# A change to a kernel

A Trainium2 kernel in raw Bass. Each change is traced through the code before it is run; then its result is given, and at the end why.

## The inputs

From the reference program:

~~~python
D_MODEL = 1024
BATCH = 1
SEQ = 512
DEPTH = 1
DEC_BATCH = 8
DEC_SEQ = 4
PAST_LEN = 1024
PAGE_SIZE = 128
HEAD_DIM = 64
FOX_HEADS = 8
DSW_HEADS = 8
FOX_W = FOX_HEADS * HEAD_DIM
DSW_W = DSW_HEADS * HEAD_DIM
DSW_WINDOWS = (128, 512, 2048)
DSW_DILATIONS = (1, 4, 16)
DSW_TAPS = DSW_WINDOWS[0] // DSW_DILATIONS[0] + 1
DSW_MAX_WINDOW = max(DSW_WINDOWS)
FFN_HIDDEN = ((8 * D_MODEL + 3 * 256 - 1) // (3 * 256)) * 256
Q_BLOCK = 128
ROPE_THETA = 10000.0
RMS_EPS = 1e-6
SCALE = HEAD_DIM ** -0.5
FORGET_BIAS_BASE = 2.0
IN_SIZES = (FOX_W, FOX_W, FOX_W, FOX_HEADS, DSW_W, DSW_W, DSW_W, D_MODEL, D_MODEL)
IN_COLS = sum(IN_SIZES)
kernel_name = "fox_dilated_window_hybrid_step"
_drawn_inputs = setup_inputs
def setup_inputs(seed: int = 0) -> dict:
    key = jax.random.key(seed)
    ks = iter(jax.random.split(key, 32))
    f32 = jnp.float32
    def nrm(shape, scale=1.0):
        return scale * jax.random.normal(next(ks), shape, f32)
    n_pages = PAST_LEN // PAGE_SIZE
    n_phys = (5 * DEC_BATCH * n_pages + 3) // 4
    win = min(DSW_MAX_WINDOW, PAST_LEN)
    inp = {}
    inp["x_prompt"] = nrm((BATCH, SEQ, D_MODEL))
    inp["x_sample"] = nrm((DEC_BATCH, DEC_SEQ, D_MODEL))
    inp["cache_k_fox"] = nrm((DEPTH, n_phys, PAGE_SIZE, FOX_HEADS, HEAD_DIM))
    inp["cache_v_fox"] = nrm((DEPTH, n_phys, PAGE_SIZE, FOX_HEADS, HEAD_DIM))
    inp["cache_logf_fox"] = jax.nn.log_sigmoid(
        FORGET_BIAS_BASE + 2.0 * jax.random.uniform(next(ks), (DEPTH, n_phys, PAGE_SIZE, FOX_HEADS), f32)
        + nrm((DEPTH, n_phys, PAGE_SIZE, FOX_HEADS), 0.5))
    inp["state_k_dsw"] = nrm((DEPTH, DEC_BATCH, win, DSW_HEADS, HEAD_DIM))
    inp["state_v_dsw"] = nrm((DEPTH, DEC_BATCH, win, DSW_HEADS, HEAD_DIM))
    inp["page_table"] = jax.random.permutation(next(ks), n_phys)[:DEC_BATCH * n_pages].reshape(
        DEC_BATCH, n_pages).astype(jnp.int32)
    inp["norm1_g"] = 1.0 + nrm((DEPTH, D_MODEL), 0.02)
    inp["w_in"] = nrm((DEPTH, D_MODEL, IN_COLS), D_MODEL ** -0.5)
    inp["b_f"] = FORGET_BIAS_BASE + 2.0 * jax.random.uniform(next(ks), (DEPTH, FOX_HEADS), f32)
    inp["q_norm_fox"] = 1.0 + nrm((DEPTH, HEAD_DIM), 0.02)
    inp["k_norm_fox"] = 1.0 + nrm((DEPTH, HEAD_DIM), 0.02)
    inp["q_norm_dsw"] = 1.0 + nrm((DEPTH, HEAD_DIM), 0.02)
    inp["k_norm_dsw"] = 1.0 + nrm((DEPTH, HEAD_DIM), 0.02)
    inp["w_o_fox"] = nrm((DEPTH, FOX_W, D_MODEL), FOX_W ** -0.5)
    inp["w_o_dsw"] = nrm((DEPTH, DSW_W, D_MODEL), DSW_W ** -0.5)
    inp["w_out"] = nrm((DEPTH, D_MODEL, D_MODEL), D_MODEL ** -0.5)
    inp["norm2_g"] = 1.0 + nrm((DEPTH, D_MODEL), 0.02)
    inp["w_gate"] = nrm((DEPTH, D_MODEL, FFN_HIDDEN), D_MODEL ** -0.5)
    inp["w_up"] = nrm((DEPTH, D_MODEL, FFN_HIDDEN), D_MODEL ** -0.5)
    inp["w_down"] = nrm((DEPTH, FFN_HIDDEN, D_MODEL), FFN_HIDDEN ** -0.5)
    return inp
def setup_inputs(seed=0):
    import zlib
    import numpy as np
    out = dict(_drawn_inputs(seed))
    spreads = {}
    factors = {'cache_logf_fox': 3.939,
     'norm1_g': 2.825,
     'q_norm_fox': 8.0,
     'k_norm_fox': 2.821,
     'q_norm_dsw': 8.0,
     'k_norm_dsw': 3.01,
     'norm2_g': 3.91}
    for name, (base, spread) in spreads.items():
        noise = np.random.default_rng([zlib.crc32(name.encode()), seed]).standard_normal(out[name].shape)
        drawn = base * np.exp(spread * noise) if base else spread * noise
        out[name] = __import__('jax').numpy.asarray(drawn.astype(out[name].dtype))
    for name, factor in factors.items():
        out[name] = (out[name] * factor).astype(out[name].dtype)
    return out
~~~

## The kernel

This version passes the check below. Parts that the changes do not touch are left out, as marked.

~~~python
import concourse.bass as bass
from concourse import mybir
from contextlib import ExitStack
D, TP, DB, DS = 1024, 512, 8, 4
TS = DB * DS
T = TP + TS
HALF = T // 2
KT = D // 128
HD, H = 64, 8
W = H * HD
NPAIR = W // 128
FFN, KF = 2816, 22
# ... lines 13 to 16 left out
PT_ = [128, 128, 128, 128, TS]
FOX, DSW = 0, 1
NCH = [NPG + 1, 6]
NALL = NCH[0] + NCH[1]
NKF = 3
KD = KF // 2
PASSES = ((0, 0), (0, 1), (1, 0))
COL_F, COL_G = 3 * W, 3 * W + H + 3 * W
BLOCKS = [W, 0, 3 * W + H + W, 3 * W + H, 2 * W, 3 * W + H + 2 * W]
C_ID, C_MEAN, C_ONE, C_TRI, C_NTRI, C_LC, C_COS, C_SIN, C_DM, C_FM = 0, 128, 256, 384, 512, 1408, 1920, 2240, 2560, 2584
C_END = 2588
def program(nc, x_prompt, x_sample, cache_k, cache_v, cache_lf, state_k, state_v, page_table, norm1_g, w_in, b_f,
# ... lines 29 to 34 left out
    with ctx:
        ctx.enter_context(nc.allow_non_contiguous_dma(reason="small parameter vectors"))
        names = set()
        def sem(name):
            return ctx.enter_context(nc.semaphore(name))
# ... lines 40 to 48 left out
        def put(shape, at=None, part=128):
            n = 1
            for s in shape:
                n *= s
            if at is None:
                at = cur[0]
                cur[0] += n + -n % 8
            assert at + n <= ARENA, (at, n)
            count[0] += 1
            return shaped(nc.alloc_sbuf_tensor_at(f"buffer{count[0]}", [part, n], f32, offset=arena_at + 4 * at)[:, :], shape)
        def put_r(name, shape, at):
            n = 1
            for s in shape:
                n *= s
            assert at + n <= ARENA, (at, n)
            t = nc.alloc_sbuf_tensor_at(name, [128, n], mybir.dt.float32r, offset=arena_at + 4 * at)
            return shaped(t[:, :], shape)
        cp = put([C_END + 4])
        ident = cp[:, C_ID:C_ID + 128]
        mean1 = cp[:, C_MEAN:C_MEAN + 128]
        ones = cp[:, C_ONE:C_ONE + 128]
        tri = cp[:, C_TRI:C_TRI + 128]
        ntri = cp[:, C_NTRI:C_NTRI + 896]
        logc = cp[:, C_LC:C_LC + 512]
        cosr = cp[:, C_COS:C_COS + 320].rearrange("p (t d) -> p t d", d=64)
        sinr = cp[:, C_SIN:C_SIN + 320].rearrange("p (t d) -> p t d", d=64)
        dmask = cp[:, C_DM:C_DM + 24].rearrange("p (c q) -> p c q", q=4)
        fmask = cp[:, C_FM:C_FM + 4]
        SEL = cur[0]
        sel = put([H, 128], part=8)
        onr = put([W], SEL)
        WDr = put([2, KD, 128], C_TRI)
        epsc = put([1])
        gains = put([4, HD])
        g1 = put([KT])
        g2 = put([KT])
# ... lines 85 to 90 stand in the diff
        lfa = put([5, H])
        negcT = put([TP], part=8)
        Qs = put([2, DB, NPAIR, 2, DS])
        mx = put([4, 1])
        mx2 = put([4, 1])
        negm = put([4, 1])
        rs = put([4, 1])
# ... lines 98 to 105 stand in the diff
        rows = put([4, 5, W], Z + 12288)
# ... lines 107 to 123 stand in the diff
        Vf = put([NCH[0], W], Z + 16896)
        Vd = put([NCH[1], W], Z + 21504)
        Kr = put([5, W], Z + 24576)
        Kx = put([4, W], Z + 2048)
        lfp = put([NCH[0], H], Z + 27136)
        cneg = put([NCH[0], H], Z + 27208)
        mp = put([128], Z + 27280)
        mcol = put([1], Z + 27408)
# ... lines 132 to 139 stand in the diff
        std2 = put([T], Z + 32256)
        tmpM = put([2, T], Z + 32800)
        Hhl = put_r("h_split", [2, KF, T], Z + 8192)
        sg = put([2, T], Z + 32128)
        tmpH = put([T], Z + 33216)
        WSD = put_r("wd_split", [2, 2, KD * 128], Z)
        yT = put([2, T], X2at)
        yst = put([2, 5, 128], X2at + 1088)
        bank = [ctx.enter_context(nc.psum_tensor(f"bank{i}", [128, 512], f32)) for i in range(8)]
# ... lines 149 to 154 left out
        xp_v = x_prompt[0].rearrange("(t p) n -> p t n", p=128)
        xs_v = x_sample.rearrange("b s n -> (b s) n")
        win_v = w_in[0].rearrange("(k p) n -> p k n", p=128)
# ... lines 158 to 163 left out
        lfs_v = lf_s[0]
        wof_v = [w[0].rearrange("(k p) n -> p k n", p=128) for w in (w_o_fox, w_o_dsw)]
        wx_v = w_out[0].rearrange("(k p) n -> p k n", p=128)
        wg_v = [w[0].rearrange("(k p) n -> p k n", p=128) for w in (w_gate, w_up)]
        wd_v = w_down[0].rearrange("(k p) n -> p k n", p=128)
# ... lines 169 to 183 stand in the diff
        st_k = sem("rows_stored")
        st_lf = sem("logf_stored")
        sts = sem("sample_rows_stored")
        cT_ps, cT_sb, cb_ps, cb_sb, nd_ok = sem("cT_in_psum"), sem("cT_ready"), sem("c_in_psum"), sem("negc_ready"), sem("ndiag_ready")
        Qs_ok = sem("Qs_ready")
        s_ps, s_mx, s_nm, p_ok, pt_ps, pt_a, pt_v, o_ps, r_ok, a_ok, at_ps, at_ok = [sem("pa_" + s) for s in (
            "scores", "max_step", "negmax", "probs", "probsT_psum", "probsT_act", "probsT_dve", "out_psum", "recip",
            "out_rows", "outT_psum", "outT_ready")]
        vf_in, l_in, vd_in = [sem(s) for s in ("vfox_in", "lfox_in", "vdsw_in")]
        k_in = [sem(f"keys_in{s}") for s in range(NKF + NCH[1])]
        w_in_ = [sem(f"w_in{s}") for s in range(4)]
        wh_ok, wl_ok, prod_ps, g_ok = sem("w_hi"), sem("w_lo"), sem("product_halves"), sem("gate_copied")
        cc_ps, cc_ok = sem("sc_in_psum"), sem("sc_ready")
        kt_ps, kt_a, kt_v, ktq = sem("skT_psum"), sem("skT_act"), sem("skT_dve"), sem("skT_used")
        sc_ps, s1_ok, mp_ok, mt_ps, m_col, dg_ok, mb_ps, sub_ok, sp_ok, sum_ok, so_ps, ri_ok, on_ok, ot_ps, sat_ok = [sem("sa_" + n) for n in (
            "scores", "biased", "chunk_max", "max_T", "max", "max_diag", "max_bc", "shifted", "probs", "sums", "outputs", "recip", "rows", "rows_T", "outT")]
        cpy = sem("state_copied")
        sg_ok, tg_ok, mt_ok, mh_ok, m_ok = sem("gates_sigmoid"), sem("merge_step"), sem("m_whole"), sem("m_hi"), sem("m_ready")
        h_ok = sem("h_ready")
        sil_ok, gm_ok, ht_ok, hh_ok, hid_ok = sem("ffn_sigmoid"), sem("ffn_gate_mul"), sem("hidden_whole"), sem("hidden_hi"), sem("hidden_ready")
        wd_in = [sem(f"wd_in{s}") for s in range(2)]
# ... lines 205 to 225 stand in the diff
            for n in range(12):
                blk, kh = n // 2, n % 2
# ... lines 228 to 235 stand in the diff
            ring = lambda s: WR[:, s].rearrange("p (k n) -> p k n", n=128)
            def pages(b, first):
                page = [sp.value_load(ptab[0:1, ds(b * NPG + n, 1)], min_val=0, max_val=n_phys - 1) for n in range(NPG)]
                if not first:
                    sp.wait_ge(cc_ps, b)
# ... lines 241 to 245 left out
                sp.dma_start(ring(0), win_v[:, :, ds(COL_G + b * 256, 128)]).then_inc(w_in_[0], 32)
                def keys(ch, src, rows=128):
                    sp.dma_start(key_rows(ch)[0:rows], src).then_inc(k_in[key_slot(ch)], 16)
                for ch in range(NCH[0]):
                    if not (first and ch < NKF):
                        sp.wait_ge(kt_ps, b * NALL + (ch - NKF + 1 if ch >= NKF else ch - 8))
# ... lines 252 to 255 left out
                for n in range(4):
                    if not first:
                        sp.wait_ge(kt_ps, b * NALL - NCH[1] + n + 1)
                    keys(NCH[0] + n, sk_v[ds(b, 1), 512 + 128 * n:640 + 128 * n].rearrange("a g n -> (a g) n"))
                if not first:
                    sp.wait_ge(kt_ps, b * NALL)
# ... lines 262 to 265 left out
                sp.dma_start(ring(1), win_v[:, :, ds(COL_G + b * 256 + 128, 128)]).then_inc(w_in_[1], 32)
# ... lines 267 to 280 left out
            for m in range(8):
                if m < 2:
                    sp.wait_ge(wl_ok, 16 + m - 1)
                elif m < 4:
                    sp.wait_ge(kt_ps, DB * NALL)
# ... lines 286 to 296 left out
            sp.wait_ge(sat_ok, 4 * DB)
            for b in range(5, DB):
                shift(b)
            for n in range(16):
                m, kh = n // 2, n % 2
                if n >= 2:
                    sp.wait_ge(dl_ok, n - 1)
                sp.dma_start(WDr[:, kh], wd_v[:, KD * kh:KD * kh + KD, m * 128:(m + 1) * 128]).then_inc(wd_in[kh], 16)
            sp.wait_ge(cpy, 16 * 2 * DB)
            sp.wait_ge(st_k, 16 * 4)
            sp.wait_ge(st_lf, 16)
            sp.wait_ge(sts, 16 * 5)
        @block.gpsimd
        def _(pool):
            nc.gpsimd.memset(epsc, EPS).then_inc(eps_ok, 1)
# ... lines 312 to 317 stand in the diff
            for blk, out_p, out_s in ((0, kfp_v, kfs_v), (2, kdp_v, kds_v)):
                pool.wait_ge(row_ok, 5 * blk + 5)
                pool.dma_start(out_p, rows[:, blk, 0:4, :]).then_inc(st_k, 16)
                if blk == 0:
                    pool.dma_start(out_s.rearrange("b s n -> (b s) n"), rows[0:TS, blk, 4, :]).then_inc(sts, 16)
                else:
                    pool.dma_start(out_s[:, PAST - DS:PAST, :], rows[0:TS, blk, 4, :]).then_inc(sts, 16)
            for k, out_p, out_s in ((0, vfp_v, vfs_v), (1, vdp_v, vds_v)):
                pool.wait_ge(z_used, 5 * (4 + k) + 5)
                pool.dma_start(out_p, vrows[:, 0:4, k * W:(k + 1) * W]).then_inc(st_k, 16)
                if k == 0:
                    pool.dma_start(out_s.rearrange("b s n -> (b s) n"), vrows[0:TS, 4, k * W:(k + 1) * W]).then_inc(sts, 16)
                else:
                    pool.dma_start(out_s[:, PAST - DS:PAST, :], vrows[0:TS, 4, k * W:(k + 1) * W]).then_inc(sts, 16)
# ... lines 332 to 334 left out
            for k in range(2):
                for j in range(2):
                    nc.gpsimd.tensor_copy(Qs[64 * j:64 * j + 64, k, :, :, j, :],
                                          qkT[64 * j:64 * j + 64, 8 + 4 * k:12 + 4 * k, TP:T].rearrange("p c (b q) -> p b c q", q=DS)).then_inc(Qs_ok, 1)
            pool.wait_ge(Qs_ok, 4)
            for h in range(H):
                pool.wait_ge(cb_sb, h + 1)
                nc.gpsimd.tensor_tensor(ndiag[:, h], negc[:, h].rearrange("p (c n) -> p c n", n=128),
                                        tri.rearrange("p (a n) -> p a n", a=1).to_broadcast([128, 4, 128]), ALU.add).then_inc(nd_ok, 1)
            pool.wait_ge(at_ok, 32)
            nc.gpsimd.memset(mp, 0.0).then_inc(z_init, 1)
            nc.gpsimd.memset(onr, 0.0).then_inc(z_init, 1)
            for t in (Vf, lfp):
# ... lines 348 to 361 stand in the diff
                    nc.scalar.activation(dst[:, hf * HALF:(hf + 1) * HALF], bank[6 + hf][:, 0:HALF], ACT.Sqrt, bias=epsc).then_inc(ok, 1)
            def hi(dst, src, whole, n, done):
                act.wait_ge(whole, n)
                nc.scalar.copy(dst, src).then_inc(done, 1)
            def wq_hi(n):
                act.wait_ge(wq_in[n % 2], 16 * (n // 2) + 16)
# ... lines 368 to 392 stand in the diff
                    nc.scalar.activation(sq[0:P, t % 2, 0:W], rows[0:P, blk, t, :], ACT.Square).then_inc(zs_ok, 1)
                wq_hi(2 * blk + 3)
                act.wait_ge(zs_sum, 5 * blk + 5)
                nc.scalar.activation(ssum[:, blk], ssum[:, blk], ACT.Sqrt, bias=epsc, scale=1.0 / HD).then_inc(zs_std, 1)
# ... lines 397 to 409 stand in the diff
            nc.scalar.copy(negcT[0:8], bank[6][0:8, :]).then_inc(cT_sb, 1)
            for u in range(0, 16, 2):
                blk, c = u // 4, u % 4
                dst = qkT[:, 8 * (blk % 2) + 4 * (blk // 2) + c]
                sc = 1.0 if blk % 2 == 0 else HD ** -0.5
                act.wait_ge(tr_ps, u + 1)
                b0 = 2 * (u % 3)
                nc.scalar.activation(dst[:, 0:TP], bank[b0][:, :], ACT.Copy, scale=sc)
                nc.scalar.activation(dst[:, TP:T], bank[b0 + 1][:, 0:TS], ACT.Copy, scale=sc).then_inc(tr_a, 1)
            act.wait_ge(st_k, 16 * 4)
            act.wait_ge(sts, 16 * 5)
            for h in range(H):
                act.wait_ge(cb_ps, h + 1)
                nc.scalar.copy(negc[:, h], bank[6 + h % 2][:, :]).then_inc(cb_sb, 1)
            def outT(p, i):
                n = 4 * p + i
                act.wait_ge(at_ps, n + 1)
                nc.scalar.copy(AT[:, p // 4, p % 4, i * 128:(i + 1) * 128],
                               bank[6 + i % 2][:, 0:128]).then_inc(at_ok, 1)
            def step(p, u, first=False, last=False):
                if not last:
# ... lines 431 to 433 left out
                    nc.scalar.activation(PP[:, u % 2, 0:N], PP[:, u % 2, 0:N], ACT.Exp, bias=negm[:, u % 4],
                                         accum_out=rs[:, u % 4]).then_inc(p_ok, 1)
                if (u - 1) % 2 == 0 and not (first and u < 1):
                    N = 128 * ((u - 1) // 2 + 1)
                    act.wait_ge(pt_ps, 8 * p + u)
                    nc.scalar.copy(PTs[:, 0, 0:N], bank[2][:, 0:N]).then_inc(pt_a, 1)
# ... lines 440 to 447 left out
            def w_hi(c, s, first=False, gates=False):
# ... lines 449 to 454 left out
                nc.scalar.copy(WS[:, s % 2, 0], WR[:, s]).then_inc(wh_ok, 1)
            def gate(b, s, hf):
                act.wait_ge(prod_ps, 4 * b + 2 * s + hf + 1)
                act.wait_ge(c_in, 16)
                nc.scalar.copy(zg[:, ds(2 * b + s, 1), hf * HALF:(hf + 1) * HALF].rearrange("p a n -> p (a n)"),
                               bank[6 + hf][:, 0:HALF]).then_inc(g_ok, 1)
            act.wait_ge(z_init, 9)
            def keysT(b, ch):
                act.wait_ge(kt_ps, b * NALL + ch + 1)
                nc.scalar.copy(KTs[:, ch % 3], bank[TB[ch % 3]][:, :]).then_inc(kt_a, 1)
            def batch(b, first=False, last=False):
# ... lines 466 to 474 left out
                nc.scalar.activation(S1, S1, ACT.Exp).then_inc(sp_ok, 1)
# ... lines 476 to 483 left out
            for ch in range(0, NALL, 2):
                keysT(0, ch)
            batch(0, first=True)
            with act.Fori(1, DB - 1) as b:
                batch(b)
            batch(DB - 1, last=True)
            w_hi(17, 1)
# ... lines 491 to 498 stand in the diff
                hi(X2[:, 0, m], tmpM[:, m % 2], mt_ok, m + 1, mh_ok)
            for c in range(26, 34):
                w_hi(c, c % 4)
            for m in range(8):
                act.wait_ge(h_ok, m + 1)
                if m >= 2:
                    act.wait_ge(sq2_used, m - 1)
                nc.scalar.activation(sq2[:, m % 2], xT[:, m], ACT.Square).then_inc(sq2_ok, 1)
            stds(sq2_used, std2_ok, std2)
            for k in range(KT):
                hi(X2[:, 0, k], tmpM[:, k % 2], ut_ok, k + 1, uh_ok)
            def d_hi(n):
# ... lines 511 to 516 left out
                nc.scalar.copy(WSD[:, s, 0], WDr[:, s].rearrange("p k n -> p (k n)")).then_inc(dh_ok, 1)
            def silu(m, s, last=False):
# ... lines 519 to 525 left out
                act.wait_ge(c_in, 16)
                nc.scalar.copy(Hhl[:, 0, ds(m, 1)].rearrange("p a n -> p (a n)"), tmpH).then_inc(hh_ok, 1)
# ... lines 528 to 536 left out
            def yrows(m, s, warm):
# ... lines 538 to 540 left out
                nc.scalar.copy(yst[:, s, 0:4, :], bank[4 + 2 * s][:, :].rearrange("p (t n) -> p t n", n=128))
                nc.scalar.copy(yst[0:TS, s, 4, :], bank[5 + 2 * s][0:TS, 0:128]).then_inc(yst_ok, 1)
                act.wait_ge(yst_ok, m + 1)
                act.dma_start(yp_v[:, :, ds(m * 128, 128)], yst[:, s, 0:4, :]).then_inc(y_st[s], 16)
                act.dma_start(ys_v[:, ds(m * 128, 128)], yst[0:TS, s, 4, :]).then_inc(y_st[s], 16)
# ... lines 546 to 549 left out
                if m >= 1:
                    yrows(m - 1, (m - 1) % 2, m >= 3)
            yrows(7, 1, True)
            for s in range(2):
                act.wait_ge(y_st[s], 32 * 4)
# ... lines 555 to 564 stand in the diff
            def scaled(std, rok, ok, g, src, sdt, tmp, whole_ok, hi_ok):
                dve.wait_ge(std, 2)
                V.reciprocal(sdt, sdt).then_inc(rok, 1)
                dve.wait_ge(rok, 1)
                for k in range(KT + 1):
                    if k < KT:
                        if k >= 2:
                            dve.wait_ge(ok, k - 1)
# ... lines 573 to 597 stand in the diff
                    P = PT_[t]
                    dve.wait_ge(zs_ok, 5 * blk + t + 1)
                    V.reduce_sum(ssum[0:P, blk, t, :], sq[0:P, t % 2, 0:W].rearrange("p (h d) -> p h d", d=HD), AX.X).then_inc(zs_sum, 1)
                wq_lo(2 * blk + 3)
                dve.wait_ge(zs_std, blk + 1)
                V.reciprocal(ssum[:, blk], ssum[:, blk]).then_inc(zs_inv, 1)
                dve.wait_ge(zs_inv, blk + 1)
                n = i0
                for t in range(5):
                    P = PT_[t]
                    r = rows[0:P, blk, t, :].rearrange("p (h d) -> p h d", d=HD)
                    inv = ssum[0:P, blk, t, :].rearrange("p (h e) -> p h e", e=1)
                    g = gains[0:P, blk:blk + 1, :]
                    V.tensor_tensor(r, r, inv.to_broadcast([P, H, HD]), ALU.mult).then_inc(row_s, 1)
                    n = n + 1
                    dve.wait_ge(row_s, n)
                    if not rope:
                        V.tensor_tensor(r, r, g.to_broadcast([P, H, HD]), ALU.mult).then_inc(row_ok, 1)
                        continue
                    V.tensor_tensor(r, r, g.to_broadcast([P, H, HD]), ALU.mult).then_inc(row_s, 1)
                    n = n + 1
                    dve.wait_ge(row_s, n)
                    a, bb = [rt[0:P, e].rearrange("p (h d) -> p h d", d=HD) for e in range(2)]
                    V.tensor_tensor(a, r, cosr[0:P, t:t + 1, :].to_broadcast([P, H, HD]), ALU.mult).then_inc(row_s, 1)
                    for e in range(2):
                        V.tensor_tensor(bb[:, :, 32 * e:32 * e + 32], r[:, :, 32 - 32 * e:64 - 32 * e],
                                        sinr[0:P, t:t + 1, 32 * e:32 * e + 32].to_broadcast([P, H, 32]), ALU.mult).then_inc(row_s, 1)
                    n = n + 3
                    dve.wait_ge(row_s, n)
                    V.tensor_tensor(r, a, bb, ALU.add).then_inc(row_ok, 1)
                return n
# ... lines 629 to 634 stand in the diff
                blk, c = u // 4, u % 4
                dst = qkT[:, 8 * (blk % 2) + 4 * (blk // 2) + c]
                sc = 1.0 if blk % 2 == 0 else HD ** -0.5
                dve.wait_ge(tr_ps, u + 1)
                b0 = 2 * (u % 3)
                V.tensor_scalar(dst[:, 0:TP], bank[b0][:, :], sc, None, ALU.mult)
                V.tensor_scalar(dst[:, TP:T], bank[b0 + 1][:, 0:TS], sc, None, ALU.mult).then_inc(tr_v, 1)
            dve.wait_ge(nd_ok, H)
            dve.wait_ge(cb_sb, H)
            def step(p, u, kind, first=False, last=False):
                if not last:
# ... lines 646 to 652 left out
                    if kind == FOX:
                        h = 2 * p + j
                        V.tensor_tensor_reduce(PP[:, u % 2, i * 128:N], bank[u % 2][:, i * 128:N],
                                               ndiag[:, h, i, :],
                                               1.0, NEG, ALU.add, ALU.max, mx[:, e]).then_inc(s_mx, 1)
                        mxs = mxs + 1
                        last_mx = mx
                        if i > 0:
                            dve.wait_ge(s_mx, mxs)
                            V.tensor_tensor_reduce(PP[:, u % 2, 0:i * 128], bank[u % 2][:, 0:i * 128],
                                                   negc[:, h, 0:i * 128],
                                                   1.0, mx[:, e], ALU.add, ALU.max, mx2[:, e]).then_inc(s_mx, 1)
                            mxs = mxs + 1
                            last_mx = mx2
                    else:
                        V.tensor_tensor_reduce(PP[:, u % 2, 0:N], bank[u % 2][:, 0:N], logc[:, (3 - i) * 128:512],
                                               1.0, NEG, ALU.add, ALU.max, mx[:, e]).then_inc(s_mx, 1)
# ... lines 670 to 672 left out
                    V.tensor_scalar(negm[:, e], last_mx[:, e], -1.0, None, ALU.mult).then_inc(s_nm, 1)
# ... lines 674 to 678 left out
                if not (first and u < 2):
                    v = (u - 2) % 8
                    n = 8 * p + u - 2
                    V.reciprocal(rinv[:, v % 4], rs[:, v % 4]).then_inc(r_ok, 1)
# ... lines 683 to 686 left out
                    V.tensor_scalar(Arow[:, (v // 2) % 2, 64 * (v % 2):64 * (v % 2) + 64], bank[4 + v % 2][:, 0:HD], rinv[:, v % 4], None, ALU.mult).then_inc(a_ok, 1)
# ... lines 688 to 693 left out
            part = [slice(0, NCH[0]), slice(NCH[0], NALL)]
            def own(k, j):
                at = 32 * k + DS * j
                return bank[4][64 * j:64 * j + 64, :].rearrange("p (c x) -> p c x", x=128)[:, :, at:at + DS]
            def w_lo(c, s):
                dve.wait_ge(wh_ok, c + 1)
                V.tensor_tensor(WS[:, s % 2, 1], WR[:, s], WS[:, s % 2, 0].bitcast(f32), ALU.subtract).then_inc(wl_ok, 1)
# ... lines 701 to 761 left out
            for m in range(8):
# ... lines 763 to 767 left out
                for k in range(2):
                    for hf in range(2):
                        c = slice(hf * HALF, (hf + 1) * HALF)
                        V.tensor_tensor(tg[:, k, c], zg[:, m + 8 * k, c], bank[b0 + 2 * k + hf][:, 0:HALF], ALU.mult).then_inc(tg_ok, 1)
                w_lo(18 + m, (18 + m) % 4)
                dve.wait_ge(tg_ok, 4 * m + 4)
                V.tensor_tensor(tmpM[:, m % 2], tg[:, 0], tg[:, 1], ALU.add).then_inc(mt_ok, 1)
# ... lines 775 to 786 left out
            dve.wait_ge(h_ok, KT)
            scaled(std2_ok, rstd2_ok, u_ok, g2, xT, std2, tmpM, ut_ok, uh_ok)
            def hidden(m, s, last=False):
                b0, c0 = 4 * s, 32 + 2 * m
                dve.wait_ge(sil_ok, 2 * m + 2)
                for hf in range(2):
                    c = slice(hf * HALF, (hf + 1) * HALF)
                    V.tensor_tensor(sg[:, s, c], sg[:, s, c], bank[b0 + hf][:, 0:HALF], ALU.mult).then_inc(gm_ok, 1)
# ... lines 795 to 803 left out
                V.tensor_tensor(Hhl[:, 1, ds(m, 1)].rearrange("p a n -> p (a n)"), tmpH,
                                Hhl[:, 0, ds(m, 1)].rearrange("p a n -> p (a n)").bitcast(f32), ALU.subtract).then_inc(hid_ok, 1)
# ... lines 806 to 816 left out
            for m in range(8):
# ... lines 818 to 823 left out
                for hf in range(2):
                    c = slice(hf * HALF, (hf + 1) * HALF)
                    i = V.tensor_tensor(yT[:, m % 2, c], xT[:, m, c], bank[2 * (m % 2) + hf][:, 0:HALF], ALU.add)
                i.then_inc(y_ok, 1)
        @block.tensor
        def _(pe):
            mm = nc.tensor.matmul
            def halves(banks, w, src, ks, done, first=True, last=True):
                for hf in range(2):
                    for n, (a, b) in enumerate(PASSES):
                        for e, k in enumerate(ks):
                            x = mm(banks[hf][:, 0:HALF], w(a, e), src[:, b, k, hf * HALF:(hf + 1) * HALF],
                                   start=(first and n == 0 and e == 0), stop=(last and n == 2 and e == len(ks) - 1))
# ... lines 837 to 878 stand in the diff
                i = mm(bank[6][0:8, :], lfx[:, j, :], ntri[:, 384 - 128 * j:896 - 128 * j], start=(j == 0), stop=(j == 3))
            i.then_inc(cT_ps, 1)
            for u in range(16):
                blk, c = u // 4, u % 4
                b0 = 2 * (u % 3)
                if c == 0:
                    pe.wait_ge(row_ok, 5 * blk + 5)
                if u == 0:
                    pe.wait_ge(z_used, 30)
                if u >= 3:
                    pe.wait_ge(tr_v if u % 2 == 0 else tr_a, (u - 3) // 2 + 1)
                for t in range(4):
                    nc.tensor.transpose(bank[b0][:, t * 128:(t + 1) * 128], rows[:, blk, t, c * 128:(c + 1) * 128], ident)
                nc.tensor.transpose(bank[b0 + 1][:, 0:TS], rows[0:TS, blk, 4, c * 128:(c + 1) * 128], ident[0:TS, 0:TS]).then_inc(tr_ps, 1)
            pe.wait_ge(cT_sb, 1)
            for h in range(H):
                if h >= 2:
                    pe.wait_ge(cb_sb, h - 1)
                mm(bank[6 + h % 2][:, :], sel[0:8, h, :], negcT[0:8], start=True, stop=True).then_inc(cb_ps, 1)
# ... lines 898 to 932 left out
            def block_out(p, i, first=False):
# ... lines 934 to 936 left out
                nc.tensor.transpose(bank[6 + i % 2][:, 0:128], Arow[:, i % 2, :], ident).then_inc(at_ps, 1)
# ... lines 938 to 1141 left out
def kernel(**inputs):
# ... lines 1143 to 1147 left out
    cpack, selin = constants()
# ... lines 1149 to 1160 left out
~~~

## The check

Each version is built for the chip and then run in the instruction-level simulator with its race detector on. The run must end, and the outputs must be finite and agree with the reference within bounds. A version can fail by a data race, a semaphore race, a deadlock, NaN or inf, wrong values, a read of memory that it has not written, or a refusal by the build. The simulator fills memory that was never written with NaN and refuses most reads of bytes that still belong to an earlier tile.

## Change 1, to the kernel above

~~~diff
--- before.py
+++ after.py
@@ -85,6 +85,8 @@
         bf = put([H])
         ptab = put([64]).bitcast(i32)
         rstd = put([T])
+        ssq = put([5])
+        rst = put([5])
         ssum = put([4, 5, H])
         lfx = put([5, H])
         lfe = put([5, H])
@@ -98,8 +100,9 @@
         rinv = put([4, 1])
         xT = put([KT, T])
         X2at = cur[0]
-        put([2, KT, T])
-        X2 = put_r("x_split", [2, KT, T], X2at)
+        put([2 * KT * T + 96])
+        X2f = put_r("x_split", [2 * KT * T + 96], X2at)
+        X2 = X2f[:, 0:2 * KT * T].rearrange("p (a k n) -> p a k n", a=2, k=KT)
         Z = cur[0]
         WQ = put([2, 4, W], Z)
         WQs = put_r("wqkv_split", [2, 2, 4, W], Z + 4096)
@@ -107,17 +110,19 @@
         xrow = put([5, D], Z + 12288)
         vrows = put([5, 2 * W], Z + 22528)
         sq = put([2, T], Z + 27648)
+        sqx = put([D], Z + 27648)
         rt = put([2, W], Z + 28736)
         wf = put([KT, H], Z + 29760)
-        wfs = put_r("wf_split", [2, KT, H], Z + 29824)
-        tmpA = put([2, T], Z + 29952)
+        xgs = put([KT, TS], Z + 29824)
+        dgx = put([5, 128], Z + 30080)
+        fT = put([640], Z + 30720, part=8)
         qkT = put([16, T], Z)
         negc = put([H, TP], Z + 12288)
         ndiag = put([H, 4, 128], Z + 16384)
         PP = put([2, TP], Z + 20480)
         PTs = put([2, TP], Z + 21504)
-        Arow = put([2, 128], Z + 27648)
-        AT = put([2, NPAIR, T], Z + 27904)
+        Arow = put([2, 128], Z + 32144)
+        AT = put([2, NPAIR, T], Z + 27792)
         WR = put([4, 1024], Z)
         WS = put_r("w_split", [2, 2, 1024], Z + 4096)
         zg = put([16, T], Z + 8192)
@@ -132,8 +137,8 @@
         dg = put([64], Z + 27416)
         ps_ = put([64], Z + 27480)
         ri = put([1], Z + 27544)
-        KTs = put([3, W], Z + 32256)
-        S1 = put([NALL, 32], Z + 33792)
+        KTs = put([3, W], Z + 32144)
+        S1 = put([NALL, 32], Z + 33680)
         Ahl = put_r("a_split", [2, 2 * NPAIR, T], Z + 16896)
         tg = put([2, T], Z + 25600)
         sq2 = put([2, T], Z + 26688)
@@ -169,15 +174,17 @@
         yp_v = y_p[0].rearrange("(t p) n -> p t n", p=128)
         ys_v = y_s.rearrange("b s n -> (b s) n")
         n_phys = ck_v.shape[0]
-        c_in, x_in, f_in = sem("consts_in"), sem("x_in"), sem("wf_in")
-        xT_ps, xT_sb = sem("xT_in_psum"), sem("xT_ready")
-        sq_ok, sq_used, std_ok, rstd_ok, xn_ok = [sem("n1_" + s) for s in ("squared", "summed", "std", "rstd", "xn_ready")]
+        c_in, p_in, id_in, g_in, f_in = sem("consts_in"), sem("params_in"), sem("ident_in"), sem("norm1_g_in"), sem("wf_in")
+        x_in = [sem(f"x_in{t}") for t in range(5)]
+        xT_ps, xT_sb, xs_ps, xs_ok, xsh_ok = sem("xT_in_psum"), sem("xT_ready"), sem("xsT_in_psum"), sem("xsT_scaled"), sem("xs_hi")
+        ss_ok, std_ok, rst_ok, dgx_ok, rb_ps, rb_ok, xn_ok = [sem("n1_" + s) for s in ("summed", "std", "rstd", "rstd_diag", "rstd_bc_psum", "rstd_bc", "xn_ready")]
+        fT_ps, fT_ok, wfg_ok, pad_ok, zn_ok = sem("fT_in_psum"), sem("fT_copied"), sem("wf_scaled"), sem("pads_zeroed"), sem("gate_normed")
         sq2_ok, sq2_used, std2_ok, rstd2_ok, u_ok = [sem("n2_" + s) for s in ("squared", "summed", "std", "rstd", "u_ready")]
         z_init, eps_ok = sem("zeroed"), sem("eps_laid")
         f_ps, lfx_ok, lfe_ok, lf_ok = sem("f_in_psum"), sem("f_biased"), sem("f_act"), sem("logf_ready")
         wq_in = [sem(f"wqkv_in{s}") for s in range(2)]
-        wqh_ok, wql_ok, wfh_ok, wfl_ok = sem("wqkv_hi"), sem("wqkv_lo"), sem("wf_hi"), sem("wf_lo")
-        xt_ok, xh_ok, ut_ok, uh_ok, ah_ok, al_ok = [sem(n) for n in ("xn_whole", "xn_hi", "u_whole", "u_hi", "a_hi", "a_lo")]
+        wqh_ok, wql_ok = sem("wqkv_hi"), sem("wqkv_lo")
+        xh_ok, ut_ok, uh_ok, ah_ok, al_ok = [sem(n) for n in ("xn_hi", "u_whole", "u_hi", "a_hi", "a_lo")]
         z_ps, z_used = sem("z_in_psum"), sem("z_copied")
         zs_ok, zs_sum, zs_std, zs_inv, row_s, row_ok = [sem("row_" + s) for s in ("squared", "summed", "std", "inverse", "step", "done")]
         tr_ps, tr_a, tr_v = sem("qkT_in_psum"), sem("qkT_copied_act"), sem("qkT_copied_dve")
@@ -205,21 +212,14 @@
         dh_ok, dl_ok = sem("wd_hi"), sem("wd_lo")
         d_ps, y_ok, yt_ps, yst_ok = sem("down_out"), sem("yT_ready"), sem("y_in_psum"), sem("y_rows_ready")
         y_st = [sem(f"y_stored{s}") for s in range(2)]
-        N_CONST = 10
+        N_PARAM = 8
         block = ctx.enter_context(nc.Block())
         @block.sync
         def _(sp):
-            sp.dma_start(cp[:, 0:C_END], cpack).then_inc(c_in, 16)
-            sp.dma_start(xrow[:, 0:4, :], xp_v).then_inc(x_in, 16)
-            sp.dma_start(xrow[0:TS, 4, :], xs_v).then_inc(x_in, 16)
-            sp.dma_start(sel[0:8], selin.rearrange("h (a c) -> h a c", c=128)).then_inc(c_in, 16)
-            sp.dma_start(g1, norm1_g[0].rearrange("(k p) -> p k", p=128)).then_inc(c_in, 16)
-            sp.dma_start(g2, norm2_g[0].rearrange("(k p) -> p k", p=128)).then_inc(c_in, 16)
-            for n, g in enumerate((kn_f, qn_f, kn_d, qn_d)):
-                sp.dma_start(gains[:, n, :], g[0:1, :].to_broadcast([128, HD])).then_inc(c_in, 16)
-            sp.dma_start(bf, b_f[0:1, :].to_broadcast([128, H])).then_inc(c_in, 16)
-            sp.dma_start(ptab[0:1, :], page_table.rearrange("b n -> (b n)").rearrange("(a n) -> a n", a=1)).then_inc(c_in, 16)
-            sp.dma_start(wf, win_v[:, :, COL_F:COL_F + H]).then_inc(f_in, 16)
+            sp.dma_start(ident, cpack[:, C_ID:C_ID + 128]).then_inc(id_in, 16)
+            sp.dma_start(xrow[0:TS, 4, :], xs_v).then_inc(x_in[4], 16)
+            for t in range(4):
+                sp.dma_start(xrow[:, t, :], xp_v[:, t, :]).then_inc(x_in[t], 16)
             def shift(b):
                 sp.dma_start(kds_v[b, 0:PAST - DS], sk_v[b, DS:PAST]).then_inc(cpy, 16)
                 sp.dma_start(vds_v[b, 0:PAST - DS], sv_v[b, DS:PAST]).then_inc(cpy, 16)
@@ -228,8 +228,12 @@
                 if n >= 2:
                     sp.wait_ge(wql_ok, n - 1)
                 sp.dma_start(WQ[:, n % 2], win_v[:, 4 * kh:4 * kh + 4, BLOCKS[blk]:BLOCKS[blk] + W]).then_inc(wq_in[n % 2], 16)
+                if n == 1:
+                    sp.dma_start(cp[:, C_MEAN:C_END], cpack[:, C_MEAN:C_END]).then_inc(c_in, 16)
+                    sp.dma_start(wf, win_v[:, :, COL_F:COL_F + H]).then_inc(f_in, 16)
                 if n % 2 and n >= 3:
                     shift(blk - 1)
+            sp.wait_ge(p_in, 16 * N_PARAM)
             sp.wait_ge(sts, 16 * 5)
             sp.wait_ge(at_ok, 32)
             sp.wait_ge(z_init, 9)
@@ -312,6 +316,15 @@
             nc.gpsimd.memset(Qs, 0.0).then_inc(z_init, 1)
             nc.gpsimd.memset(lfx, 0.0).then_inc(z_init, 1)
             nc.gpsimd.memset(ssum, 1.0).then_inc(z_init, 1)
+            nc.gpsimd.memset(ssq, 1.0).then_inc(pad_ok, 1)
+            nc.gpsimd.memset(X2f[:, 2 * KT * T:].bitcast(f32), 0.0).then_inc(pad_ok, 1)
+            nc.gpsimd.memset(fT[0:8], 0.0).then_inc(pad_ok, 1)
+            pool.dma_start(sel[0:8], selin.rearrange("h (a c) -> h a c", c=128)).then_inc(p_in, 16)
+            for n, g in enumerate((kn_f, qn_f, kn_d, qn_d)):
+                pool.dma_start(gains[:, n, :], g[0:1, :].to_broadcast([128, HD])).then_inc(p_in, 16)
+            pool.dma_start(bf, b_f[0:1, :].to_broadcast([128, H])).then_inc(p_in, 16)
+            pool.dma_start(ptab[0:1, :], page_table.rearrange("b n -> (b n)").rearrange("(a n) -> a n", a=1)).then_inc(p_in, 16)
+            pool.dma_start(g2, norm2_g[0].rearrange("(k p) -> p k", p=128)).then_inc(p_in, 16)
             pool.wait_ge(lf_ok, 3)
             pool.dma_start(lf_p[0, 0].rearrange("(t p) h -> p t h", p=128), lfx[:, 0:4, :]).then_inc(st_lf, 16)
             pool.dma_start(lfs_v.rearrange("b s h -> (b s) h"), lfx[0:TS, 4, :]).then_inc(sts, 16)
@@ -348,14 +361,12 @@
                 nc.gpsimd.memset(t[:, NPG, :], 0.0).then_inc(z_init, 1)
             nc.gpsimd.memset(Vd[:, 5, :], 0.0).then_inc(z_init, 1)
             nc.gpsimd.memset(key_rows(NALL - 1), 0.0).then_inc(z_init, 1)
+            pool.wait_ge(rb_ok, 2)
+            for n in range(16):
+                pool.wait_ge(g_ok, 2 * n + 2)
+                nc.gpsimd.tensor_tensor(zg[:, n, :], zg[:, n, :], rstd, ALU.mult).then_inc(zn_ok, 1)
         @block.scalar
         def _(act):
-            def squares(ok, used, inn, src, dst):
-                for k in range(KT):
-                    act.wait_ge(inn, k + 1)
-                    if k >= 2:
-                        act.wait_ge(used, k - 1)
-                    nc.scalar.activation(dst[:, k % 2], src[:, k], ACT.Square).then_inc(ok, 1)
             def stds(used, ok, dst):
                 act.wait_ge(used, KT)
                 for hf in range(2):
@@ -368,25 +379,49 @@
                 if n >= 2:
                     act.wait_ge(z_ps, 5 * (n - 1))
                 nc.scalar.copy(WQs[:, n % 2, 0], WQ[:, n % 2]).then_inc(wqh_ok, 1)
-            act.wait_ge(c_in, 16 * N_CONST)
+            act.dma_start(g1, norm1_g[0].rearrange("(k p) -> p k", p=128)).then_inc(g_in, 16)
+            act.wait_ge(pad_ok, 1)
+            for n, t in enumerate((4, 0, 1, 2, 3)):
+                P = PT_[t]
+                act.wait_ge(x_in[t], 16)
+                if n:
+                    act.wait_ge(ss_ok, n)
+                nc.scalar.activation(sqx[0:P], xrow[0:P, t, :], ACT.Square, accum_out=ssq[0:P, t:t + 1]).then_inc(ss_ok, 1)
             act.wait_ge(eps_ok, 1)
-            squares(sq_ok, sq_used, xT_sb, xT, sq)
-            stds(sq_used, std_ok, rstd)
-            hi(wfs[:, 0], wf, f_in, 16, wfh_ok)
+            act.wait_ge(ss_ok, 5)
+            nc.scalar.activation(ssq, ssq, ACT.Sqrt, bias=epsc, scale=1.0 / D).then_inc(std_ok, 1)
+            act.wait_ge(g_in, 16)
+            act.wait_ge(xs_ok, 1)
+            nc.scalar.copy(X2[:, 0, :, TP:T], xgs).then_inc(xsh_ok, 1)
             for k in range(KT):
-                hi(X2[:, 0, k], tmpA[:, k % 2], xt_ok, k + 1, xh_ok)
-            wq_hi(0)
+                act.wait_ge(xT_ps, k + 1)
+                nc.scalar.activation(X2[:, 0, k, 0:TP], bank[k][:, :], ACT.Copy, scale=g1[:, k:k + 1]).then_inc(xh_ok, 1)
+                if k == 4:
+                    wq_hi(0)
+            for k in range(KT):
+                act.wait_ge(xn_ok, k + 2)
+                nc.scalar.copy(xT[:, k, 0:TP], bank[k][:, :]).then_inc(xT_sb, 1)
             wq_hi(1)
-            act.wait_ge(lfx_ok, 3)
-            nc.scalar.activation(lfe, lfe, ACT.Exp, scale=-1.0).then_inc(lfe_ok, 1)
-            act.wait_ge(lfe_ok, 1)
-            nc.scalar.activation(lfe, lfe, ACT.Ln, bias=1.0).then_inc(lfe_ok, 1)
+            act.wait_ge(rst_ok, 1)
+            def rstd_rows():
+                act.wait_ge(rb_ps, 1)
+                act.wait_ge(fT_ps, 1)
+                nc.scalar.copy(rstd[:, 0:TP], bank[6][:, :]).then_inc(rb_ok, 1)
+                nc.scalar.copy(rstd[:, TP:T], bank[7][:, 0:TS]).then_inc(rb_ok, 1)
+                act.wait_ge(pad_ok, 3)
+                nc.scalar.copy(fT[0:8, 0:TP], bank[5][0:8, :]).then_inc(fT_ok, 1)
+                nc.scalar.copy(fT[0:8, TP:T], bank[7][0:8, TS:2 * TS]).then_inc(fT_ok, 1)
+            def forget_exp():
+                act.wait_ge(lfx_ok, 6)
+                nc.scalar.activation(lfe, lfe, ACT.Exp, scale=-1.0).then_inc(lfe_ok, 1)
+                act.wait_ge(lfe_ok, 1)
+                nc.scalar.activation(lfe, lfe, ACT.Ln, bias=1.0).then_inc(lfe_ok, 1)
             def rows_block(blk):
                 wq_hi(2 * blk + 2)
                 for t in range(5):
                     P = PT_[t]
                     act.wait_ge(z_ps, 10 * blk + 5 + t + 1)
-                    nc.scalar.copy(rows[0:P, blk, t, :], bank[t][128 - P:128, :]).then_inc(z_used, 1)
+                    nc.scalar.activation(rows[0:P, blk, t, :], bank[t][0:P, :], ACT.Copy, scale=rst[0:P, t:t + 1]).then_inc(z_used, 1)
                     act.wait_ge(z_used, 5 * blk + t + 1)
                     if 5 * blk + t >= 2:
                         act.wait_ge(zs_sum, 5 * blk + t - 1)
@@ -397,13 +432,17 @@
             act.wait_ge(z_init, 3)
             for blk in range(4):
                 rows_block(blk)
+                if blk == 0:
+                    rstd_rows()
+                if blk == 2:
+                    forget_exp()
             for k in range(2):
                 if k == 0:
                     wq_hi(10)
                 for t in range(5):
                     P = PT_[t]
                     act.wait_ge(z_ps, 10 * (4 + k) + 5 + t + 1)
-                    nc.scalar.copy(vrows[0:P, t, k * W:(k + 1) * W], bank[t][128 - P:128, :]).then_inc(z_used, 1)
+                    nc.scalar.activation(vrows[0:P, t, k * W:(k + 1) * W], bank[t][0:P, :], ACT.Copy, scale=rst[0:P, t:t + 1]).then_inc(z_used, 1)
                 if k == 0:
                     wq_hi(11)
             act.wait_ge(cT_ps, 1)
@@ -491,8 +530,7 @@
             for k in range(2 * NPAIR):
                 hi(Ahl[:, 0, k], AT[:, k // NPAIR, k % NPAIR], sat_ok, 4 * DB, ah_ok)
             for m in range(8):
-                if m == 0:
-                    act.wait_ge(g_ok, 4 * DB)
+                act.wait_ge(zn_ok, m + 9)
                 nc.scalar.activation(zg[:, m:m + 9:8, :], zg[:, m:m + 9:8, :], ACT.Sigmoid).then_inc(sg_ok, 1)
             for m in range(8):
                 w_hi(18 + m, (18 + m) % 4)
@@ -555,10 +593,6 @@
         @block.vector
         def _(dve):
             V = nc.vector
-            for k in range(KT):
-                dve.wait_ge(xT_ps, k + 1)
-                V.tensor_copy(xT[:, k, 0:TP], bank[2 * (k % 2)][:, :])
-                V.tensor_copy(xT[:, k, TP:T], bank[2 * (k % 2) + 1][:, 0:TS]).then_inc(xT_sb, 1)
             def lo(dst, whole, part, done_hi, n, done):
                 dve.wait_ge(done_hi, n)
                 V.tensor_tensor(dst, whole, part.bitcast(f32), ALU.subtract).then_inc(done, 1)
@@ -573,25 +607,41 @@
                         V.scalar_tensor_tensor(tmp[:, k % 2], src[:, k], g[:, k:k + 1], sdt, ALU.mult, ALU.mult).then_inc(whole_ok, 1)
                     if k >= 1:
                         lo(X2[:, 1, k - 1], tmp[:, (k - 1) % 2], X2[:, 0, k - 1], hi_ok, k, ok)
-            dve.wait_ge(xT_sb, KT)
-            dve.wait_ge(c_in, 16 * N_CONST)
-            lo(wfs[:, 1], wf, wfs[:, 0], wfh_ok, 1, wfl_ok)
-            scaled(std_ok, rstd_ok, xn_ok, g1, xT, rstd, tmpA, xt_ok, xh_ok)
+            dve.wait_ge(g_in, 16)
+            dve.wait_ge(xs_ps, 1)
+            xs_rows = bank[7][:, 0:KT * TS].rearrange("p (k n) -> p k n", n=TS)
+            V.tensor_tensor(xgs, xs_rows, g1.rearrange("p (k e) -> p k e", e=1).to_broadcast([128, KT, TS]), ALU.mult).then_inc(xs_ok, 1)
+            V.tensor_copy(xT[:, :, TP:T], xs_rows).then_inc(xs_ok, 1)
+            dve.wait_ge(xs_ok, 1)
+            lo(X2[:, 1, :, TP:T], xgs, X2[:, 0, :, TP:T], xsh_ok, 1, xn_ok)
+            for k in range(KT):
+                dve.wait_ge(xh_ok, k + 1)
+                V.scalar_tensor_tensor(X2[:, 1, k, 0:TP], bank[k][:, :], g1[:, k:k + 1], X2[:, 0, k, 0:TP].bitcast(f32), ALU.mult, ALU.subtract).then_inc(xn_ok, 1)
             wq_lo = lambda n: lo(WQs[:, n % 2, 1], WQ[:, n % 2], WQs[:, n % 2, 0], wqh_ok, n + 1, wql_ok)
             wq_lo(0)
+            dve.wait_ge(std_ok, 1)
+            V.reciprocal(rst, ssq).then_inc(rst_ok, 1)
+            dve.wait_ge(rst_ok, 1)
+            for t in range(5):
+                V.tensor_scalar(dgx[:, t, :], ident, rst[:, t:t + 1], None, ALU.mult).then_inc(dgx_ok, 1)
             wq_lo(1)
-            dve.wait_ge(f_ps, 1)
+            dve.wait_ge(f_in, 16)
+            V.tensor_tensor(wf, wf, g1.rearrange("p (k e) -> p k e", e=1).to_broadcast([128, KT, H]), ALU.mult).then_inc(wfg_ok, 1)
+            def forget_bias():
+                dve.wait_ge(f_ps, 1)
+                for t in range(5):
+                    P = PT_[t]
+                    V.scalar_tensor_tensor(lfx[0:P, t, :], bank[5][0:P, t * H:(t + 1) * H], rst[0:P, t:t + 1], bf[0:P], ALU.mult, ALU.add).then_inc(lfx_ok, 1)
+                dve.wait_ge(lfx_ok, 5)
+                V.scalar_tensor_tensor(lfe, lfx, -1.0, lfx, ALU.mult, ALU.max).then_inc(lfx_ok, 1)
+                V.tensor_scalar(lfa, lfx, 0.0, None, ALU.min).then_inc(lf_ok, 1)
+            def forget_log():
+                dve.wait_ge(lf_ok, 1)
+                dve.wait_ge(lfe_ok, 2)
+                V.tensor_tensor(lfx, lfa, lfe, ALU.subtract).then_inc(lf_ok, 2)
+            dve.wait_ge(c_in, 16)
+            dve.wait_ge(p_in, 16 * N_PARAM)
             dve.wait_ge(z_init, 3)
-            fp = bank[5][:, 0:40].rearrange("p (t h) -> p t h", h=H)
-            bfb = bf.rearrange("p (a h) -> p a h", a=1)
-            V.tensor_tensor(lfx[:, 0:4], fp[:, 0:4], bfb.to_broadcast([128, 4, H]), ALU.add).then_inc(lfx_ok, 1)
-            V.tensor_tensor(lfx[0:TS, 4], fp[96:128, 4], bf[96:128], ALU.add).then_inc(lfx_ok, 1)
-            dve.wait_ge(lfx_ok, 2)
-            V.scalar_tensor_tensor(lfe, lfx, -1.0, lfx, ALU.mult, ALU.max).then_inc(lfx_ok, 1)
-            V.tensor_scalar(lfa, lfx, 0.0, None, ALU.min).then_inc(lf_ok, 1)
-            dve.wait_ge(lf_ok, 1)
-            dve.wait_ge(lfe_ok, 2)
-            V.tensor_tensor(lfx, lfa, lfe, ALU.subtract).then_inc(lf_ok, 2)
             def norm_block(blk, rope, i0):
                 wq_lo(2 * blk + 2)
                 for t in range(5):
@@ -629,6 +679,10 @@
             n = 0
             for blk in range(4):
                 n = norm_block(blk, blk >= 2, n)
+                if blk == 1:
+                    forget_bias()
+                if blk == 2:
+                    forget_log()
             wq_lo(10)
             wq_lo(11)
             for u in range(1, 16, 2):
@@ -837,42 +891,63 @@
                     if done is not None:
                         x.then_inc(done, 1)
                 return x
-            pe.wait_ge(c_in, 16 * N_CONST)
-            pe.wait_ge(x_in, 32)
+            pe.wait_ge(id_in, 16)
+            pe.wait_ge(x_in[4], 16)
             for k in range(KT):
-                if k >= 2:
-                    pe.wait_ge(xT_sb, k - 1)
-                for t in range(4):
-                    nc.tensor.transpose(bank[2 * (k % 2)][:, t * 128:(t + 1) * 128], xrow[:, t, k * 128:(k + 1) * 128], ident)
-                nc.tensor.transpose(bank[2 * (k % 2) + 1][:, 0:TS], xrow[0:TS, 4, k * 128:(k + 1) * 128], ident[0:TS, 0:TS]).then_inc(xT_ps, 1)
+                i = nc.tensor.transpose(bank[7][:, k * TS:(k + 1) * TS], xrow[0:TS, 4, k * 128:(k + 1) * 128], ident[0:TS, 0:TS])
+            i.then_inc(xs_ps, 1)
+            for t in range(4):
+                pe.wait_ge(x_in[t], 16)
+                for k in range(KT):
+                    if t == 0 and k == 7:
+                        pe.wait_ge(xs_ok, 2)
+                    i = nc.tensor.transpose(bank[k][:, t * 128:(t + 1) * 128], xrow[:, t, k * 128:(k + 1) * 128], ident)
+                    if t == 3:
+                        i.then_inc(xT_ps, 1)
             def mean_square(ok, used, src):
                 for k in range(KT):
                     pe.wait_ge(ok, k + 1)
                     for hf in range(2):
                         i = mm(bank[6 + hf][:, 0:HALF], mean1, src[:, k % 2, hf * HALF:(hf + 1) * HALF], start=(k == 0), stop=(k == KT - 1))
                     i.then_inc(used, 1)
-            mean_square(sq_ok, sq_used, sq)
-            tile = [slice(t * 128, t * 128 + 128) for t in range(4)] + [slice(T - 128, T)]
-            pe.wait_ge(xn_ok, KT)
-            pe.wait_ge(wfl_ok, 1)
-            for t in range(5):
-                for n, (a, b) in enumerate(PASSES):
-                    for k in range(KT):
-                        i = mm(bank[5][:, 8 * t:8 * t + 8], X2[:, a, k, tile[t]], wfs[:, b, k, :], start=(n == 0 and k == 0), stop=(n == 2 and k == KT - 1))
-            i.then_inc(f_ps, 1)
+            def x_tile(a, k, t):
+                at = (a * KT + k) * T + t * 128
+                return X2f[:, at:at + 128]
             def qkv(blk, first):
                 for kh in range(2):
                     pe.wait_ge(wql_ok, 2 * blk + kh + 1)
                     for t in range(5):
                         if not first and kh == 0:
                             pe.wait_ge(z_used, 5 * blk + t - 4)
+                        if first and kh == 0:
+                            pe.wait_ge(xT_sb, t + 1)
+                            pe.wait_ge(xn_ok, 5 if t < 4 else KT + 1)
                         for n, (a, b) in enumerate(PASSES):
                             for k in range(4):
-                                x = mm(bank[t][:, :], X2[:, a, 4 * kh + k, tile[t]], WQs[:, kh, b, k, :],
+                                x = mm(bank[t][:, :], x_tile(a, 4 * kh + k, t), WQs[:, kh, b, k, :],
                                        start=(kh == 0 and n == 0 and k == 0), stop=(kh == 1 and n == 2 and k == 3))
                         x.then_inc(z_ps, 1)
+            pe.wait_ge(pad_ok, 2)
             qkv(0, True)
-            with pe.Fori(1, 6) as blk:
+            pe.wait_ge(xT_sb, KT)
+            pe.wait_ge(c_in, 16)
+            pe.wait_ge(p_in, 16 * N_PARAM)
+            pe.wait_ge(dgx_ok, 5)
+            for t in range(4):
+                mm(bank[6][:, t * 128:(t + 1) * 128], ones, dgx[:, t, :], start=True, stop=True)
+            mm(bank[7][:, 0:TS], ones[0:TS], dgx[0:TS, 4, 0:TS], start=True, stop=True).then_inc(rb_ps, 1)
+            pe.wait_ge(wfg_ok, 1)
+            for k in range(KT):
+                mm(bank[5][0:8, :], wf[:, k, :], xT[:, k, 0:TP], start=(k == 0), stop=(k == KT - 1))
+            for k in range(KT):
+                i = mm(bank[7][0:8, TS:2 * TS], wf[:, k, :], xT[:, k, TP:T], start=(k == 0), stop=(k == KT - 1))
+            i.then_inc(fT_ps, 1)
+            qkv(1, False)
+            pe.wait_ge(fT_ok, 2)
+            for t in range(5):
+                i = nc.tensor.transpose(bank[5][:, t * H:(t + 1) * H], fT[0:8, t * 128:(t + 1) * 128], ident[0:8, 0:8])
+            i.then_inc(f_ps, 1)
+            with pe.Fori(2, 6) as blk:
                 qkv(blk, False)
             pe.wait_ge(lf_ok, 3)
             for j in range(4):
~~~

### Trace

1. Diff, in order.
   - New `ssq`, `rst`. `X2` gains a 96-float pad through `X2f`.
   - `sqx`, `xgs`, `dgx`, `fT` are placed in the Z area. `Arow`, `AT`, `KTs`, `S1` move.
   - Semaphores are renamed; `x_in` becomes five.
   - SP loads ident, x by tile, then the remaining constants after weight n=1. Pool zeroes pads and issues eight `p_in` DMAs. Act loads `g1`.
   - Act takes row sums of squares, makes `X2` hi from PSUM, copies `xT`, and scales rows by `rst`.
   - DVE makes the lo parts, `rst`, `dgx`, and the scaled `wf`. PE gets new transposes, `x_tile`, the rstd broadcast and `fT`.
   - Pool multiplies `zg` by `rstd`; the sigmoids wait on `zn_ok`.

2. Space. `ssq` and `rst` add 16 floats and the pad adds 96, so Z moves up 112. With NALL = 15, as nine plus six implies, the highest printed end was S1: 33792+480 = 34272. It is now 33680+480 = 34160, exactly 112 lower, so the arena end is unchanged.

3. Overlaps.
   - `AT` is 27792 to 32144 (4352 floats), above `ri` (27544) and `sq2`'s end (27776).
   - `sqx` is 27648 to 28672, below `rt` at 28736.
   - `wf` ends 29824, `xgs` 30080, `dgx` 30720, `fT` 31360. All lie under `AT`, which is first written long after they have been used (the attention follows `lf_ok` 3).
   - `Arow` is 32144 to 32400, now on top of `KTs`. Can act write `KTs` while PE still reads `Arow`? Act waits `z_init` 9; Pool increments it past 3 only after `at_ok` 32, and each `at_ok` follows its `at_ps`. Every `Arow` read is therefore over.
   - `xrow` lies under `rows` blocks 0 and 1. Act writes `rows` after `z_ps`, which PE raises after its transposes, and act's own squares are closed by `ss_ok` 5.

4. Squares. Order 4,0,1,2,3, each behind `x_in[t]`. `act.wait_ge(ss_ok, n)` orders reuse of `sqx`. `ssq` column 4, partitions 32 to 127, is 1.0 through `pad_ok` 1, so the Sqrt over all 128 rows reads written, finite values. `pad_ok` has three increments from one Pool queue; the Trainium skill describes each Q7 core as strict FIFO with an instruction complete only when all eight are, so values 1, 2 and 3 name fixed memsets.

5. Transposes. Bank 7 columns 0 to 255 take the sample rows, then `xs_ps`. DVE reads them twice, `xs_ok` 1 and 2. PE's overwrite of bank 7 (t=0, k=7) waits `xs_ok` 2. DVE needs `g_in` and `xs_ps` only, so no cycle. `xT_ps` rises at t=3 only, k=0 to 7; afterwards PE leaves bank k alone until z.

6. Banks shared by act and DVE. Act reads bank k for hi, then `xh_ok` k+1; DVE reads it for lo, giving `xn_ok` k+2 (the sample lo is the first count). Act's second read, `xT[:, k, 0:TP]`, waits `xn_ok` k+2. At k=0 that is 2, at k=7 it is 9, which is the total of 1+8. Different engines meet only on different banks, which is what the Trainium skill demands of PSUM. DVE's `scalar_tensor_tensor` has one PSUM tensor and one SBUF tensor.

7. `x_tile` for t=4 starts at column 512 of chunk k and runs 128: 32 sample columns plus 96 of the next chunk. Are those written? At kh=0, k=3 it reaches chunk 4; PE waits `xn_ok` KT+1 = 9 for t=4, so all hi and lo exist. At a=1, k=7 it ends at 8704+96, the pad, behind `pad_ok` 2. For t<4, `xn_ok` 5 covers chunks 0 to 3; kh=1 comes after the 9. Results sit in partitions 0 to 31, matching `bank[t][0:P, :]`. Bank t is overwritten after `xT_sb` t+1.

8. Startup weights: act runs `wq_hi(0)` at k=4, needing only the DMA. DVE runs `wq_lo(0)`, `rst`, `dgx`, `wq_lo(1)`. Act's `wq_hi(1)` precedes `rst_ok`. PE's kh=1 needs `wql_ok` 2. Nothing waits backwards.

9. Broadcast and forget logits. After `xT_sb` 8, banks 5, 6 and 7 are free. `ones.T @ dgx` puts rst[n] in every partition. `bank[7]` columns 0:32 are one finished group before columns 32:64 start, so clearing bits costs nothing. `wf` is scaled by g1 in place before `wfg_ok`; `xT` is raw; the result times `rst` plus `bf` is the normed logit. `ident` on DVE is ordered through `xs_ps`, which PE raises after `id_in`. `fT` columns 544 to 639 are zero; act overwrites the rest after `pad_ok` 3, so the t=4 transpose reads written memory.

10. Could the interleaving deadlock? Act: rows_block(0), `rstd_rows`, rows_block(1). rows_block(0) needs `z_ps` 10 and DVE's norm_block(0), whose `wq_lo(2)` and `wq_lo(3)` follow act's hi copies. `rstd_rows` needs `fT_ps`, which PE raises before qkv(1). PE's `fT_ok` wait comes after qkv(1), which needs `z_used` 1 to 5 and `wql_ok` 4, all from block 0. `f_ps` then frees `forget_bias` after norm_block(1). `forget_exp` waits `lfx_ok` 6 (5+1); `forget_log` waits `lfe_ok` 2 after block 2. Block 3's rows need `wql_ok` 8, given in norm_block(2). No cycle.

11. PSUM later: DVE's read of bank 5 and act's reads of 6 and 7 precede `lf_ok` 3, on which PE waits before cT in bank 6 and before the tr banks. qkv uses 0 to 4 meanwhile.

12. Parameters: 1+4+1+1+1 = 8 = `N_PARAM`. DVE, PE and SP wait on the full 128; `g2` is thereby covered on DVE. Act dropped its c_in wait but reads `g1` after `g_in` and `epsc` after `eps_ok`. `c_in` now has one DMA, and the waits are 16.

13. Gates are linear in X2, now without rstd. Pool multiplies row n after `g_ok` 2n+2 (two halves per row) and `rb_ok` 2. The sigmoid of rows m and m+8 needs n = m+8, that is `zn_ok` m+9; m=7 needs 16, the total. Pool's later rows are not those the sigmoid rewrites. All operands are in SBUF.

14. q, k and v rows take `rst` per token before their own squares. Every printed consumer of X2 (rows, v, gates) and of the raw logits receives rstd once.

15. Weighing. The riskiest access is the t=4 `x_tile` read into the next chunk and pad, closed by `xn_ok` KT+1 and `pad_ok` 2. Smaller doubts remain: whether the builder accepts ACT.Copy with a per-partition scale and a pad written through an f32 view of an fp32r tensor. No printed line shows a fault, so a pass is expected.

Verdict before the run: it passes the check (chance of passing: 83 in 100).

### Result

The version passed the check. It also gave the right result on a Trainium2 chip.

## Why change 1 passed

A near version failed with a data race:

~~~text
PsumBankConflict: PSUM bank conflict (core 0): DVE READ(bank0) and the earlier Activation READ(bank0) both use PSUM bank 0, partitions 0-31, and nothing orders them: the earlier instruction is Activation instruction #18 and engine DVE is only synchronized with Activation instructions through #9.
Prior Instruction I-933 : ACT TensorCopy out=[dt.float32@buffer25_73_set:[[4352, 128], [1, 512]]] in=[dt.float32@bank0_set:[[512, 128], [1, 512]]]  update:S[xT_ready]++1
[cut]
~~~

From that version to this one:

~~~diff
--- before.py
+++ after.py
@@ -400,4 +400,5 @@
                     wq_hi(0)
             for k in range(KT):
+                act.wait_ge(xn_ok, k + 2)
                 nc.scalar.copy(xT[:, k, 0:TP], bank[k][:, :]).then_inc(xT_sb, 1)
             wq_hi(1)
@@ -405,7 +406,7 @@
             def rstd_rows():
                 act.wait_ge(rb_ps, 1)
+                act.wait_ge(fT_ps, 1)
                 nc.scalar.copy(rstd[:, 0:TP], bank[6][:, :]).then_inc(rb_ok, 1)
                 nc.scalar.copy(rstd[:, TP:T], bank[7][:, 0:TS]).then_inc(rb_ok, 1)
-                act.wait_ge(fT_ps, 1)
                 act.wait_ge(pad_ok, 3)
                 nc.scalar.copy(fT[0:8, 0:TP], bank[5][0:8, :]).then_inc(fT_ok, 1)
~~~

The easiest place to break is bank k after the transposes, because two engines read it. Act makes hi with `nc.scalar.activation(X2[:, 0, k, 0:TP], bank[k][:, :], ...)`. DVE reads the same bank for lo after `dve.wait_ge(xh_ok, k + 1)`. Act then reads it again for `xT[:, k, 0:TP]`.

The deciding rule is in the Trainium skill's PSUM page, and the message agrees: two engines on one bank and quadrant conflict even when both only read.

`act.wait_ge(xn_ok, k + 2)` orders the pair. The sample lo is the first `xn_ok` increment, so k=0 needs 2 and k=7 needs 9.

The near version lacked that wait. Its message names I-933, an ACT TensorCopy from bank0 with `update:S[xT_ready]++1`, which is the `xT` copy. The DVE side is the lo `scalar_tensor_tensor` at k=0. Counting back from that copy, #18, over `wq_hi(0)` and the hi activations of k=7 to 1, #9 is the hi activation of k=0, so DVE had waited only for `xh_ok` 1.

The other differing line puts `act.wait_ge(fT_ps, 1)` before the copies from banks 6 and 7. With only `rb_ps`, Act could read `bank[7][:, 0:TS]` while PE wrote `bank[7][0:8, TS:2 * TS]`, the same bank and an overlapping quadrant. The message does not name that pair. The near version on a chip: not run.

The trace in hindsight. The forecast was right, and there is a slip in step 14: the printed `vrows` copies scale by `rst` but are never squared. Step 6 decided it: it found Act's second read of bank k, closed it with `xn_ok` k+2, and its counts of 2, 9 and 1+8 recompute. That is the pair the near version's message reports.

One gap remains. Of steps 9 to 11 only step 10 names `fT_ps`, and only for deadlock. They never set Act's copy of `bank[7][:, 0:TS]` against PE's writes to columns 32 to 63 of that bank.

The result settles both doubts of step 15: the builder accepts `ACT.Copy` with a per-partition scale, and the pad zeroed through `.bitcast(f32)`. Step 13 leans on left-out lines: PE's gate products and Act's calls of `gate` are not printed.

To carry over. When a change makes two engines read one PSUM bank directly, or puts a second product in a bank being copied out, check that a wait separates every cross-engine pair on that bank and quadrant, including reads against reads and disjoint columns.
